# A change to a kernel

A Trainium2 kernel in Tile for eight cores. Each change is traced through the code before it is run; then its result is given, and at the end why.

## The inputs

From the reference program:

~~~python
D_MODEL = 1024
BATCH = 1
SEQ = 512
DEPTH = 1
PLE_DIM = 256
GRID_W = 64
ATTN_HEAD_DIM = 64
ATTN_HEADS = (D_MODEL // 2) // ATTN_HEAD_DIM
ATTN_KV_HEADS = ATTN_HEADS // 4
RET_HEAD_DIM = 128
RET_HEADS = (D_MODEL // 2) // RET_HEAD_DIM
ATTN_Q_W = ATTN_HEADS * ATTN_HEAD_DIM
ATTN_KV_W = ATTN_KV_HEADS * ATTN_HEAD_DIM
RET_W = RET_HEADS * RET_HEAD_DIM
IN_SPLITS = (ATTN_Q_W, ATTN_KV_W, ATTN_KV_W, RET_W, RET_W, RET_W, RET_W, D_MODEL, D_MODEL)
IN_W = ATTN_Q_W + 2 * ATTN_KV_W + 4 * RET_W + 2 * D_MODEL
D_FF = 4 * D_MODEL
Q_BLOCK = 128
RET_CHUNK = 128
ROPE_THETA = 10000.0
NORM_EPS = 1e-6
GN_EPS = 1e-5
kernel_name = "hybrid_gqa_retention_gated_encoder"
_drawn_inputs = setup_float32
def setup_float32(seed: int = 0) -> dict:
    key = jax.random.key(0)
    ks = jax.random.split(key, 20)
    f32 = jnp.float32
    def w(k, shape, fan_in):
        return jax.random.normal(k, shape, f32) * (fan_in ** -0.5)
    def gain(k, shape):
        return 1.0 + 0.05 * jax.random.normal(k, shape, f32)
    gamma0 = 1.0 - 2.0 ** (-5.0 - jnp.arange(RET_HEADS, dtype=f32))
    logit0 = jnp.log(gamma0) - jnp.log1p(-gamma0)
    decay_logit = logit0[None, None, :] + 0.05 * jax.random.normal(ks[5], (DEPTH, 2, RET_HEADS), f32)
    return {
        "x": jax.random.normal(ks[0], (BATCH, SEQ, D_MODEL), f32),
        "p": jax.random.normal(ks[1], (DEPTH, BATCH, SEQ, PLE_DIM), f32),
        "mix_norm": gain(ks[2], (DEPTH, D_MODEL)),
        "w_in": w(ks[3], (DEPTH, D_MODEL, IN_W), D_MODEL),
        "attn_q_norm": gain(ks[4], (DEPTH, ATTN_HEAD_DIM)),
        "attn_k_norm": gain(ks[6], (DEPTH, ATTN_HEAD_DIM)),
        "ret_decay_logit": decay_logit,
        "ret_norm_gain": gain(ks[7], (DEPTH, RET_W)),
        "w_attn_o": w(ks[8], (DEPTH, ATTN_Q_W, D_MODEL), ATTN_Q_W),
        "w_ret_o": w(ks[9], (DEPTH, RET_W, D_MODEL), RET_W),
        "w_out": w(ks[10], (DEPTH, D_MODEL, D_MODEL), D_MODEL),
        "mlp_norm": gain(ks[11], (DEPTH, D_MODEL)),
        "w_up": w(ks[12], (DEPTH, D_MODEL, D_FF), D_MODEL),
        "w_down": w(ks[13], (DEPTH, D_FF, D_MODEL), D_FF),
        "ple_norm": gain(ks[14], (DEPTH, D_MODEL)),
        "w_ple_gate": w(ks[15], (DEPTH, D_MODEL, D_MODEL), D_MODEL),
        "w_ple": w(ks[16], (DEPTH, PLE_DIM, D_MODEL), PLE_DIM),
        "final_norm": gain(ks[17], (D_MODEL,)),
    }
def setup_float32(seed=0):
    import zlib
    import numpy as np
    out = dict(_drawn_inputs(seed))
    spreads = {}
    factors = {'attn_q_norm': 8.0, 'attn_k_norm': 8.0, 'ret_norm_gain': 3.557, 'ple_norm': 27.29}
    for name, (base, spread) in spreads.items():
        noise = np.random.default_rng([zlib.crc32(name.encode()), seed]).standard_normal(out[name].shape)
        drawn = base * np.exp(spread * noise) if base else spread * noise
        out[name] = __import__('jax').numpy.asarray(drawn.astype(out[name].dtype))
    for name, factor in factors.items():
        out[name] = (out[name] * factor).astype(out[name].dtype)
    return out
def setup_inputs():
    return {k: jnp.asarray(v).astype(jnp.bfloat16) for k, v in setup_float32(0).items()}
~~~

## The kernel

This version passes the check below. Parts that the changes do not touch are left out, as marked.

~~~python
import ml_dtypes
import numpy as np
import concourse.bass as bass
from concourse import mybir
from concourse.kernels.custom_comms.operand import DstId, remote_transfer
from concourse.libnrt import PhysicalAddress, get_dma_mask_from_physical, logical_to_physical_core_id
G8 = [list(range(8))]
BF = mybir.dt.bfloat16
F32 = mybir.dt.float32
AF = mybir.ActivationFunctionType
ALU = mybir.AluOpType
AX = mybir.AxisListType
CORES = ("core_a", "core_b", "hbm")
def input_shard_spec():
    return {
        "p": (None, None, CORES, None),
        "w_up": (None, None, CORES),
        "w_down": (None, CORES, None),
    }
def _rope(head_dim):
    n = head_dim // 4
    freqs = (10000.0 ** (-np.arange(n, dtype=np.float32) / n)).astype(np.float32)
    row = np.repeat(np.arange(8, dtype=np.float32), 64)
    col = np.tile(np.arange(64, dtype=np.float32), 8)
    ang = np.concatenate([row[:, None] * freqs, col[:, None] * freqs], -1)
    return np.cos(ang).astype(np.float32), np.sin(ang).astype(np.float32)
def _tables():
# ... lines 28 to 42 left out
                    if it == 0:
                        sel[hf, g % 128, g // 128, p] = 1.0
    bf = ml_dtypes.bfloat16
    return (np.ascontiguousarray(ta.reshape(128, 256)), tq.reshape(256, 256).astype(bf), sel.reshape(256, 256).astype(bf), off.reshape(256, 1))
def kernel(tc, ins, outs):
    nc = tc.nc
    out = outs[0]
    ta_d, tq_d, sel_d, off_d = [nc.inline_tensor(t, name=n) for t, n in zip(_tables(), ("tab_a", "tab_q", "tab_sel", "tab_off"))]
    w_in = ins["w_in"]
    with tc.sbuf_pool(name="sb", bufs=1) as sb, tc.psum_pool(name="psp", bufs=8) as pp, \
            tc.manual_schedule(engines={mybir.EngineType.PE, mybir.EngineType.Activation, mybir.EngineType.DVE, mybir.EngineType.SP, mybir.EngineType.Pool}):
        SHARE = {"rl": "xn", "dn": "hT", "uT": "hTq", "mA": "qa", "mB": "qb", "zg0": "qn", "zg1": "dist",
                 "sm": "CT", "x1p": "ST", "yf": "junk1", "x2": "RB", "sq3": "junk0"}
        def T(shape, dt, name):
            return sb.tile(shape, dt, name=name, tag=SHARE.get(name, name))
        def PS(shape, dt, name):
            return pp.tile(shape, dt, name=name, tag="ps")
        g_rxs = [T([128, 8, 64], BF, f"g_rx{g}") for g in range(2)]
        kv_rx = T([128, 2, 512], BF, "kv_rx")
        oT_rx = T([128, 4, 64], BF, "oT_rx")
        ry_rx = T([128, 8, 32], BF, "ry_rx")
        z_rx = T([128, 4, 8, 2, 64], BF, "z_rx")
        PIECES = [(0, 2), (2, 2), (4, 2), (6, 1), (7, 1)]
        m_rx = [T([128, 8, n, 64], BF, f"m_rx{i}") for i, (_, n) in enumerate(PIECES)]
        out_rx = z_rx[:].rearrange("p a b c d -> p (a b c d)").rearrange("p (r d) -> p r d", r=8)
        shared = [t[:] for t in (kv_rx, *g_rxs, oT_rx, ry_rx, z_rx, *m_rx)]
        ones = T([128, 128], BF, "ones")
        nc.vector.memset(ones[:], 1.0)
        wz = T([128, 512], BF, "wz")
        nc.vector.memset(wz[:], 0.0)
        eps = T([128, 2], F32, "eps")
        nc.vector.memset(eps[:], 1e-6)
        ident = T([128, 128], BF, "ident")
        nc.gpsimd.affine_select(out=ident[:], in_=ones[:], compare_op=ALU.is_equal, fill=0.0, base=0,
                                pattern=[[-1, 128]], channel_multiplier=1)
        xn = T([128, 4, 1024], BF, "xn")
        gn8 = T([8, 128], BF, "gn8")
        gn16 = T([16, 128], BF, "gn16")
        nc.sync.dma_start(out=gn8[0:8, :], in_=ins["mix_norm"][0, :].rearrange("(k p) -> k p", p=128))
        for t in range(4):
            (nc.sync if t == 1 else nc.scalar).dma_start(out=xn[:, t, :], in_=ins["x"][0, t * 128:(t + 1) * 128, :])
        nc.scalar.preload_act_table_set("natural_log_exp_and_others")
        ta = T([128, 4, 2, 32], F32, "ta")
        aqk = T([128, 2, 64], BF, "aqk")
        pid = nc.sync.partition_id()
        vpid = nc.vector.partition_id()
        h = pid // 2
        hf = pid % 2
        kvh = pid // 4
        def wload(dst, col, n):
            nc.sync.dma_start(out=dst, in_=w_in[0, :, bass.ds(col, n)].rearrange("(k p) n -> p k n", p=128))
        wA = T([128, 8, 192], BF, "wA")
        wload(wA[:, :, 0:64], pid * 64, 64)
        wload(wA[:, :, 64:128], kvh * 64 + 512, 64)
        wload(wA[:, :, 128:192], kvh * 64 + 640, 64)
        nc.sync.dma_start(out=ta[:], in_=ta_d[:, :].rearrange("p (a b c) -> p a b c", a=4, b=2))
        nc.sync.dma_start(out=aqk[:, 0, :], in_=ins["attn_q_norm"][0, :].partition_broadcast(128))
        nc.sync.dma_start(out=aqk[:, 1, :], in_=ins["attn_k_norm"][0, :].partition_broadcast(128))
        dl = T([128, 2], BF, "dl")
        nc.sync.dma_start(out=dl[:], in_=ins["ret_decay_logit"][0, :, bass.ds(h, 1)].rearrange("a b -> (a b)").partition_broadcast(128))
        off = T([128, 1], F32, "off")
        nc.sync.dma_start(out=off[:], in_=off_d[bass.ds(hf * 128, 128), :])
        sel = T([128, 2, 128], BF, "sel")
        nc.sync.dma_start(out=sel[:], in_=sel_d[bass.ds(hf * 128, 128), :].rearrange("p (a b) -> p a b", a=2))
        wR = T([128, 8, 256], BF, "wR")
        wload(wR[:, :, 0:128], h * 128 + 1280, 128)
# ... lines 109 to 111 left out
        tqb = T([128, 2, 2, 64], BF, "tqb")
        nc.sync.dma_start(out=tqb[:], in_=tq_d[bass.ds(hf * 128, 128), :].rearrange("p (a b c) -> p a b c", a=2, b=2))
        wQ = T([128, 8, 256], BF, "wQ")
        wload(wQ[:, :, 0:128], h * 128 + 768, 128)
        wload(wQ[:, :, 128:256], h * 128 + 2304, 128)
        rgn = T([128, 128], BF, "rgn")
        nc.sync.dma_start(out=rgn[:], in_=ins["ret_norm_gain"][0, bass.ds(h * 128, 128)].partition_broadcast(128))
        xo = T([64, 1024], BF, "xo")
        nc.sync.dma_start(out=xo[:], in_=ins["x"][0, bass.ds(pid * 64, 64), :])
        wao = T([128, 4, 1024], BF, "wao")
        for j in range(4):
            nc.sync.dma_start(out=wao[:, j, :], in_=ins["w_attn_o"][0, :, :].rearrange("(r j p) n -> j r p n", r=8, j=4)[j])
        wro = T([128, 4, 1024], BF, "wro")
        wout = T([128, 8, 1024], BF, "wout")
        wup = T([128, 8, 512], BF, "wup")
        wdn = T([128, 4, 1024], BF, "wdn")
        wpg = T([128, 8, 1024], BF, "wpg")
        wpl = T([128, 2, 1024], BF, "wpl")
        pn = T([64, 256], BF, "pn")
        fgb = T([128, 512], BF, "fgb")
        def kload(dst, src, i, n, gate=None):
            if gate is not None:
                nc.vector.tensor_copy(out=dst[0:1, i, 0:1], in_=gate)
            nc.sync.dma_start(out=dst[:, i:i + n, :], in_=src[0, i * 128:(i + n) * 128, :].rearrange("(k p) n -> p k n", p=128))
        def load_wout(i, gate=None):
            g, hh = i // 2, i % 2
            dst = wout[:].rearrange("p (b k g) n -> p b g k n", b=2, g=2)[:, hh, g]
            if gate is not None:
                nc.vector.tensor_copy(out=dst[0:1, 0, 0:1], in_=gate)
            nc.sync.dma_start(out=dst, in_=ins["w_out"][0].rearrange("(b k g p) n -> b g p k n", b=2, g=2, p=128)[hh, g])
        for i, n in enumerate(("mlp_norm", "ple_norm")):
            nc.gpsimd.dma_start(out=gn16[i * 8:8 + i * 8, :], in_=ins[n][0, :].rearrange("(k p) -> k p", p=128))
        ident2 = T([128, 128], BF, "ident2")
        nc.gpsimd.tensor_scalar(out=ident2[:], in0=ident[:], scalar1=2.0, scalar2=None, op0=ALU.mult)
        pair = T([128, 128], F32, "pair")
        for a in range(2):
            nc.gpsimd.tensor_copy(out=pair[:, a * 64:a * 64 + 64], in_=ident[:, 0:64])
            nc.gpsimd.tensor_tensor(out=pair[:, a * 64:a * 64 + 64], in0=pair[:, a * 64:a * 64 + 64], in1=ident[:, 64:128], op=ALU.add)
        mhalf = T([128, 64], F32, "mhalf")
        nc.gpsimd.memset(mhalf[:], -0.5)
        def rsqrt_pool(dst, src, n, p=128):
            nc.gpsimd.tensor_tensor(out=dst, in0=src, in1=mhalf[0:p, 0:n], op=ALU.pow)
        def rsqrt_act(dst, src, scale):
            nc.scalar.activation(out=dst, in_=src, func=AF.Ln, scale=scale, bias=eps[:, 0:1])
            nc.scalar.activation(out=dst, in_=dst, func=AF.Exp, scale=-0.5)
        dist = T([128, 1024], F32, "dist")
        for a in range(2):
            nc.gpsimd.iota(dist[:, a * 512:a * 512 + 512].rearrange("p (b c d) -> p b c d", b=2, c=8), pattern=[[-256, 2], [64, 8], [1, 32]], base=-32 * a,
                           channel_multiplier=-1, allow_small_or_imprecise_dtypes=True)
        vv = T([128, 4, 65], BF, "vv")
        nc.gpsimd.memset(vv[:, :, 64:65], 1.0)
        qkT = T([65, 2, 512], BF, "qkT")
        nc.gpsimd.memset(qkT[64:65, 1, :], 1.0)
        def warm(n):
            pw = PS([128, 512], F32, "warm_ps")
            for i in range(n):
                nc.tensor.matmul(pw[:], ones[:], wz[:], start=True, stop=True)
        warm(7)
        with tc.collective(replica_groups=G8, shared_outs=shared, sems=5 + 4 + len(PIECES) + 4) as cc:
            sems = list(cc.sems)
            def send(dst, src, **kw):
                s = sems.pop(0)
                inc = cc.remote_dma_broadcast_einops(dst, src, remote_sem=s, **kw)
                cc.wait_inc(s, inc, acquire=[dst])
            def share2(dst, src):
                sem = sems.pop(0)
                for arm in tc.SwitchCoreId([mybir.EngineType.Pool], n=512):
                    rank = arm.logical % 8
                    transfers = []
                    for i, r in enumerate((rank, rank ^ 1)):
                        to = logical_to_physical_core_id(arm.logical - rank + r, arm.node_id_4, trn_type="TRN2")
                        pa = PhysicalAddress.from_phys(to)
                        mask = get_dma_mask_from_physical(arm.pa.phys, to)
                        mask = sum(1 << e for e in [e for e in range(16) if mask >> e & 1][i * 8:i * 8 + 8])
                        transfers.append(remote_transfer(dst_ids=[DstId(rid=pa.rid, pnc=pa.pnc)], dma_engine_mask=mask, remote_sem=sem.sem,
                                                         src=src, dst=dst[:, rank % 2]))
                    cc.remote_dma_fused(transfers)
                cc.wait_inc(sem, 16, acquire=[dst])
            QUARTER = [(slice(c * 64, c * 64 + 64), slice(e * 256, e * 256 + 256)) for e in range(2) for c in range(2)]
            def gather0(dst, src):
                four = [sems.pop(0) for _ in range(4)]
                for arm in tc.SwitchCoreId([mybir.EngineType.Pool], n=512):
                    rank = arm.logical % 8
# ... lines 195 to 197 left out
                    mask = sum(1 << e for e in [e for e in range(16) if mask >> e & 1][:8])
                    for i, sem in enumerate(four):
                        c2, ch = QUARTER[i]
                        cc.remote_dma(dst[c2, rank, ch], src[c2, ch], remote_sem=sem, pid=pa.pnc, routing_id=pa.rid, dma_engine_mask=mask)
                    if rank == 0:
                        for i, sem in enumerate(four):
                            c2, ch = QUARTER[i]
                            cc.wait_inc(sem, 64, acquire=[dst[c2, :, ch]])
            gf = T([128, 24], F32, "gf")
            gps = PS([128, 8], BF, "gps")
# ... lines 208 to 213 left out
            def sq_act(t):
                nc.scalar.activation(out=junk[0][:], in_=xn[:, t, :], func=AF.Square, accum_out=ss1[:, t:t + 1])
            def sq_dve(t):
                nc.vector.scalar_tensor_tensor(out=junk[1][:], in0=xn[:, t, :], scalar=1.0, in1=xn[:, t, :], op0=ALU.mult,
                                               op1=ALU.mult, accum_out=ss1[:, t:t + 1])
            def xT(kt):
                ps = PS([128, 512], BF, "xT_ps")
                for t in range(4):
                    nc.tensor.transpose(ps[:, t * 128:(t + 1) * 128], xn[:, t, kt * 128:(kt + 1) * 128], ident[:])
                if kt % 3 == 0:
                    nc.scalar.activation(out=hT[:, kt, :], in_=ps[:], func=AF.Copy, scale=gf[:, kt:kt + 1])
                else:
                    nc.vector.tensor_scalar(out=hT[:, kt, :], in0=ps[:], scalar1=gf[:, kt:kt + 1], scalar2=None, op0=ALU.mult)
            warm(4)
            sq_act(0)
            sq_dve(1)
# ... lines 230 to 233 left out
            rsqrt_act(rstd1[:], ss1[:], 1.0 / 1024)
            warm(2)
            CT = T([128, 4, 2, 64], F32, "CT")
            ST = T([128, 4, 2, 64], F32, "ST")
            def tabA():
                for i in range(2):
                    g1 = aqk[:, i, 0:32].unsqueeze(1).broadcast_to([128, 4, 32])
                    g2 = aqk[:, i, 32:64].unsqueeze(1).broadcast_to([128, 4, 32])
                    nc.vector.tensor_tensor(out=CT[:, :, i, 0:32], in0=ta[:, :, 0, :], in1=g1, op=ALU.mult)
                    nc.gpsimd.tensor_tensor(out=CT[:, :, i, 32:64], in0=ta[:, :, 0, :], in1=g2, op=ALU.mult)
                    nc.vector.scalar_tensor_tensor(out=ST[:, :, i, 0:32], in0=ta[:, :, 1, :], scalar=-1.0, in1=g2, op0=ALU.mult, op1=ALU.mult)
                    nc.gpsimd.tensor_tensor(out=ST[:, :, i, 32:64], in0=ta[:, :, 1, :], in1=g1, op=ALU.mult)
            sqj = T([128, 4, 2, 64], F32, "sqj")
            ssq = T([128, 4, 2], F32, "ssq")
# ... lines 248 to 253 left out
            def projA(t):
                ps = psA[t]
                for kt in range(8):
                    nc.tensor.matmul(ps[:], hT[:, kt, t * 128:(t + 1) * 128], wA[:, kt, :], start=(kt == 0), stop=(kt == 7))
            def statA(t):
                nc.scalar.activation(out=sqj[:, t], in_=psA[t][:, 0:128].rearrange("p (a d) -> p a d", a=2), func=AF.Square, scale=rstd1[:, t:t + 1])
            def sumA(hh):
                s2 = slice(hh * 2, hh * 2 + 2)
                nc.vector.tensor_reduce(out=ssq[:, s2], in_=sqj[:, s2], axis=AX.X, op=ALU.add)
            def normA(hh):
                s2 = slice(hh * 2, hh * 2 + 2)
                rsqrt_act(rqk[:, s2], ssq[:, s2], 1.0 / 64)
                nc.vector.tensor_tensor(out=rqk[:, s2], in0=rqk[:, s2], in1=rstd1[:, s2].unsqueeze(2).broadcast_to([128, 2, 2]), op=ALU.mult)
                for t in (hh * 2, hh * 2 + 1):
                    nc.vector.tensor_tensor(out=qn[:, t], in0=psA[t][:, 0:128].rearrange("p (a d) -> p a d", a=2),
                                            in1=rqk[:, t].unsqueeze(2).broadcast_to([128, 2, 64]), op=ALU.mult)
            def evacV(t):
                nc.scalar.activation(out=vv[:, t, 0:64], in_=psA[t][:, 128:192], func=AF.Copy, scale=rstd1[:, t:t + 1])
            def ropeA(hh):
                s2 = slice(hh * 2, hh * 2 + 2)
                nc.vector.tensor_tensor(out=qa[:, s2], in0=qn[:, s2], in1=CT[:, s2], op=ALU.mult)
                nc.vector.tensor_tensor(out=qb[:, s2, :, 0:32], in0=qn[:, s2, :, 32:64], in1=ST[:, s2, :, 0:32], op=ALU.mult)
                nc.vector.tensor_tensor(out=qb[:, s2, :, 32:64], in0=qn[:, s2, :, 0:32], in1=ST[:, s2, :, 32:64], op=ALU.mult)
                nc.vector.tensor_tensor(out=qr[:, s2], in0=qa[:, s2], in1=qb[:, s2], op=ALU.add)
            def transA(hh):
                pt = PS([64, 2, 256], BF, "qkT_ps")
                for t2 in range(2):
                    t = hh * 2 + t2
                    for a in range(2):
                        nc.tensor.transpose(pt[:, a, t2 * 128:(t2 + 1) * 128], qr[:, t, a, :], ident[:])
                nc.vector.tensor_copy(out=qkT[0:64, :, hh * 256:(hh + 1) * 256], in_=pt[:])
# ... lines 285 to 289 left out
            def rope128(dst, a, b, src, tab, n):
                half = lambda ap, i: ap[:, :, i * 64:(i + 1) * 64]
                c2 = tab[:, :, 0, :].unsqueeze(2).broadcast_to([128, n, 2, 64])
                nc.vector.tensor_tensor(out=a.rearrange("p t (a d) -> p t a d", a=2), in0=src.rearrange("p t (a d) -> p t a d", a=2), in1=c2, op=ALU.mult)
# ... lines 294 to 298 left out
            def projK(it):
                ps = psK[it] = PS([128, 256], F32, "K_ps")
                for kt in range(8):
                    nc.tensor.matmul(ps[:], hTq[:, kt, it * 4:(it + 1) * 4, :].rearrange("p s r -> p (s r)"), wR[:, kt, :], start=(kt == 0), stop=(kt == 7))
            def evacK(it):
                ps = psK[it]
                r = rstdq[:, it:it + 1]
                nc.scalar.activation(out=rkf[:, it, :], in_=ps[:, 0:128], func=AF.Copy, scale=r)
                nc.scalar.activation(out=kx[:, 256 + it * 128:384 + it * 128], in_=ps[:, 128:256], func=AF.Copy, scale=r)
            def transK():
                pk = PS([128, 256], BF, "rkT_ps")
                for it in range(2):
                    nc.tensor.transpose(pk[:, it * 128:(it + 1) * 128], kr[:, it, :], ident[:])
                nc.scalar.copy(out=kx[:, 0:256], in_=pk[:])
                share2(kv_rx[:], kx[:])
            negm = T([128, 4], BF, "negm")
            PT = T([128, 4, 512], BF, "PT")
            def scoreS(t):
                ps = PS([128, 512], F32, "S_ps")
                nc.tensor.matmul(ps[:], qkT[0:64, 0, t * 128:(t + 1) * 128], qkT[0:64, 1, :], start=True, stop=True)
                nc.vector.tensor_reduce(out=negm[:, t:t + 1], in_=ps[:], axis=AX.X, op=ALU.max, negate=True)
            def rowmax(hh):
                psm = PS([1, 256], F32, "m_ps")
                for t2 in range(2):
                    t = hh * 2 + t2
                    nc.tensor.matmul(psm[:, t2 * 128:(t2 + 1) * 128], negm[:, t:t + 1], ident[:], start=True, stop=True)
                nc.scalar.copy(out=qkT[64:65, 0, hh * 256:hh * 256 + 256], in_=psm[:])
# ... lines 326 to 347 left out
            def transO():
                pst = PS([64, 512], BF, "oT_ps")
                for t in range(4):
                    nc.tensor.transpose(pst[:, t * 128:(t + 1) * 128], on[:, t, :], ident[:])
                nc.scalar.copy(out=oT[:], in_=pst[:])
                send(oT_rx[:], oT[:], rearrange="R (j p) (S f) -> S (R p) j f", sizes={"j": 4, "p": 16})
# ... lines 354 to 358 left out
            def decay_a():
                nc.scalar.activation(out=da[:], in_=dl[:], func=AF.Abs)
                nc.scalar.activation(out=da[:], in_=da[:], func=AF.Exp, scale=-1.0)
                nc.scalar.activation(out=da[:], in_=da[:], func=AF.Ln, bias=1.0)
            def decay():
                nc.vector.scalar_tensor_tensor(out=lg[:], in0=dl[:], scalar=0.0, in1=da[:], op0=ALU.min, op1=ALU.subtract)
                nc.vector.tensor_scalar(out=cst[:, 0:1], in0=off[:], scalar1=-1.0, scalar2=None, op0=ALU.mult)
                nc.vector.scalar_tensor_tensor(out=cst[:, 1:2], in0=lg[:, 0:1], scalar=-1.0, in1=lg[:, 1:2], op0=ALU.mult, op1=ALU.subtract)
                nc.vector.tensor_tensor(out=cst[:, 2:3], in0=cst[:, 0:1], in1=lg[:, 1:2], op=ALU.mult)
                nc.gpsimd.tensor_scalar(out=dw[:], in0=dist[:], scalar1=cst[:, 0:1], scalar2=cst[:, 1:2], op0=ALU.min, op1=ALU.mult)
                nc.gpsimd.tensor_scalar(out=dist[:], in0=dist[:], scalar1=lg[:, 0:1], scalar2=None, op0=ALU.mult)
            rgnh = T([128, 128], F32, "rgnh")
            def decay2():
                nc.gpsimd.tensor_tensor(out=dw[:], in0=dist[:], in1=dw[:], op=ALU.add)
            def decay_exp():
                nc.scalar.activation(out=Dm[:].rearrange("p a b -> p (a b)"), in_=dw[:], func=AF.Exp, bias=cst[:, 2:3])
            hTq = T([128, 8, 8, 32], BF, "hTq")
            vhf = vpid % 2
            def copyQ(i):
                nc.vector.tensor_copy(out=hTq[:, i * 4:(i + 1) * 4], in_=hT[:, i * 4:(i + 1) * 4, :].rearrange("p k (s r) -> p k s r", s=8)[:, :, :, bass.ds(vhf * 32, 32)])
# ... lines 379 to 382 left out
            def splitR():
                nc.vector.tensor_copy(out=rhl[:, :, 0], in_=rstd1[:])
                nc.vector.tensor_tensor(out=rhl[:, :, 1], in0=rstd1[:], in1=rhl[:, :, 0], op=ALU.subtract)
            def statQ():
                psr = PS([128, 2, 2], F32, "rq_ps")
                for it in range(2):
                    for tt in range(2):
                        nc.tensor.matmul(psr[:, it, :], sel[:, tt, :], rhl[:, it * 2 + tt, :], start=(tt == 0), stop=(tt == 1))
                nc.vector.tensor_reduce(out=rstdq[:], in_=psr[:], axis=AX.X, op=ALU.add)
            psQ = {}
            def projQ(it):
                ps = psQ[it] = PS([128, 256], F32, "Q_ps")
                for kt in range(8):
                    nc.tensor.matmul(ps[:], hTq[:, kt, it * 4:(it + 1) * 4, :].rearrange("p s r -> p (s r)"), wQ[:, kt, :], start=(kt == 0), stop=(kt == 7))
            def evacQ(it):
                ps = psQ[it]
                nc.scalar.activation(out=rqf[:, it, :], in_=ps[:, 0:128], func=AF.Copy, scale=rstdq[:, it:it + 1])
                nc.scalar.activation(out=rgf[:, it, :], in_=ps[:, 128:256], func=AF.Copy, scale=rstdq[:, it:it + 1])
# ... lines 401 to 404 left out
            def transQ():
                pq = PS([128, 256], BF, "rqT_ps")
                for it in range(2):
                    nc.tensor.transpose(pq[:, it * 128:(it + 1) * 128], qr2[:, it, :], ident[:])
                nc.vector.tensor_copy(out=rqT[:], in_=pq[:])
            RS = T([128, 4, 256], BF, "RS")
            def scoreR(j2):
                ps = PS([128, 2, 256], F32, "R_ps")
                for j in range(2):
                    jt = j2 * 2 + j
                    nc.tensor.matmul(ps[:, j, :], kv_rx[:, j2, j * 128:(j + 1) * 128], rqT[:], start=True, stop=True)
                nc.vector.tensor_tensor(out=RS[:, j2 * 2:j2 * 2 + 2, :], in0=ps[:], in1=Dm[:, j2 * 2:j2 * 2 + 2, :], op=ALU.mult)
# ... lines 417 to 425 left out
            def silu_a():
                nc.gpsimd.tensor_scalar(out=rgnh[:], in0=rgn[:], scalar1=0.5, scalar2=None, op0=ALU.mult)
                nc.gpsimd.tensor_tensor(out=rgh[:], in0=rgf[:], in1=rgnh[:].unsqueeze(1).broadcast_to([128, 2, 128]), op=ALU.mult)
            def silu_b():
                nc.scalar.activation(out=thg[:], in_=rgf[:], func=AF.Tanh, scale=0.5)
                nc.vector.scalar_tensor_tensor(out=gsl[:], in0=thg[:], scalar=1.0, in1=rgh[:], op0=ALU.add, op1=ALU.mult)
            psY = []
            def retY():
                psy = PS([128, 2, 128], F32, "y_ps")
                psY.append(psy)
                for it in range(2):
                    for jt in range(4):
                        nc.tensor.matmul(psy[:, it, :], RS[:, jt, it * 128:(it + 1) * 128], kv_rx[:, jt // 2, 256 + jt % 2 * 128:384 + jt % 2 * 128], start=(jt == 0), stop=(jt == 3))
# ... lines 439 to 447 left out
            def retN():
                psy = psY[0]
                for it in range(2):
                    nc.vector.scalar_tensor_tensor(out=ryn[:, it, :], in0=psy[:, it, :], scalar=mv[:, it, 0:1], in1=gsl[:, it, :],
                                                   op0=ALU.subtract, op1=ALU.mult)
            def retD():
                for it in range(2):
                    nc.vector.tensor_scalar(out=dgy[:, it, :], in0=ident[:], scalar1=grs[:, it:it + 1], scalar2=None, op0=ALU.mult)
            def transY():
                psyt = PS([128, 256], F32, "yT_ps")
                for it in range(2):
                    nc.tensor.matmul(psyt[:, it * 128:(it + 1) * 128], ryn[:, it, :], dgy[:, it, :], start=True, stop=True)
                nc.vector.tensor_copy(out=ryT[:], in_=psyt[:])
                send(ry_rx[:], ryT[:], rearrange="R p (S f) -> S p R f")
            dg = T([128, 4, 128], BF, "dg")
            RB = T([128, 512], F32, "RB")
            tg = T([128, 2, 512], BF, "tg")
            ev = lambda ap, g: ap.rearrange("p (a b) f -> p a b f", b=2)[:, :, g, :]
            def rowBg():
                for t in range(4):
                    nc.vector.tensor_scalar(out=dg[:, t, :], in0=ident[:], scalar1=rstd1[:, t:t + 1], scalar2=None, op0=ALU.mult)
            def rowB():
                RBp = PS([128, 512], F32, "RB_ps")
                for t in range(4):
                    nc.tensor.matmul(RBp[:, t * 128:(t + 1) * 128], ones[:], dg[:, t, :], start=True, stop=True)
                nc.scalar.copy(out=RB[:], in_=RBp[:])
            psG = [None, None]
            def sendG(g):
                send(g_rxs[g][:], tg[:, g, :], rearrange="R p (S f) -> S p R f")
            def projG(g, half):
                if half == 0:
                    psG[g] = PS([128, 512], F32, "G_ps")
                ps = psG[g]
                for kt in range(half * 4, half * 4 + 4):
                    nc.tensor.matmul(ps[:], wG[:, kt, g * 128:(g + 1) * 128], hT[:, kt, :], start=(kt == 0), stop=(kt == 7))
            zgs = [T([128, 512], F32, f"zg{g}") for g in range(2)]
            def gateZ(g):
                nc.vector.tensor_tensor(out=zgs[g][:], in0=psG[g][:], in1=RB[:], op=ALU.mult)
            def gateT(g):
                nc.scalar.activation(out=tg[:, g, :], in_=zgs[g][:], func=AF.Tanh, scale=0.5)
                sendG(g)
            def gps2():
                gp = PS([128, 16], BF, "gps2")
                nc.tensor.transpose(gp[:], gn16[:], ident[0:16, 0:16])
                nc.vector.tensor_copy(out=gf[:, 8:24], in_=gp[:])
            copyQ(0)
            copyQ(1)
# ... lines 495 to 527 left out
            rope128(kr[:], ka[:], kb[:], rkf[:], tqb[:], 2)
            kload(wro, ins["w_ret_o"], 0, 2, kr[0:1, 1, 0:1])
            projQ(0)
            scoreS(0)
# ... lines 532 to 534 left out
            transK()
            kload(wro, ins["w_ret_o"], 2, 2, kx[0:1, 0:1])
            for i in range(3):
                load_wout(i)
            kload(wup, ins["w_up"], 0, 4)
            scoreS(3)
            evacQ(0)
# ... lines 542 to 565 left out
            retD()
            transY()
            transO()
            gateZ(1)
            gateT(1)
            pxo = PS([128, 8, 64], BF, "xoT_ps")
            for kt in range(8):
                nc.tensor.transpose(pxo[:, kt, :], xo[:, kt * 128:(kt + 1) * 128], ident[0:64, 0:64])
            warm(3)
            xoT = T([128, 8, 64], BF, "xoT")
            nc.scalar.copy(out=xoT[:], in_=pxo[:])
            mg = T([128, 8, 64], BF, "mg")
            mA = T([128, 8, 64], F32, "mA")
            mB = T([128, 2, 4, 64], F32, "mB")
            pr = [PS([128, 4, 64], F32, f"Br_ps{i}") for i in range(2)]
            pa = [PS([128, 4, 64], F32, f"Ba_ps{i}") for i in range(2)]
            load_wout(3, ryT[0:1, 0:1])
            kload(wup, ins["w_up"], 4, 4)
            warm(3)
            for g in range(2):
                for m4 in range(4):
                    m = m4 * 2 + g
                    for kt in range(4):
                        nc.tensor.matmul(pr[g][:, m4, :], wro[:, kt, m * 128:(m + 1) * 128],
                                         ry_rx[:, kt * 2:kt * 2 + 2, :].rearrange("p a r -> p (a r)"), start=(kt == 0), stop=(kt == 3))
                for m4 in range(4):
                    m = m4 * 2 + g
                    for kt in range(4):
                        nc.tensor.matmul(pa[g][:, m4, :], wao[:, kt, m * 128:(m + 1) * 128], oT_rx[:, kt, :], start=(kt == 0), stop=(kt == 3))
                nc.vector.scalar_tensor_tensor(out=mB[:, g], in0=g_rxs[g][:, 4:8], scalar=1.0, in1=pr[g][:], op0=ALU.add, op1=ALU.mult)
                nc.vector.scalar_tensor_tensor(out=ev(mA[:], g), in0=g_rxs[g][:, 0:4], scalar=1.0, in1=pa[g][:], op0=ALU.add, op1=ALU.mult)
                nc.vector.tensor_tensor(out=ev(mg[:], g), in0=ev(mA[:], g), in1=mB[:, g], op=ALU.add)
            gh = T([128, 8], F32, "gh")
            nc.vector.tensor_scalar(out=gh[:], in0=gf[:, 8:16], scalar1=0.5, scalar2=None, op0=ALU.mult)
            pc = [PS([128, 2, 64], F32, f"C_ps{i}") for i in range(4)]
            z = T([128, 8, 64], BF, "z")
            x1 = T([128, 8, 64], F32, "x1")
            sq1 = T([128, 8, 64], BF, "sq1")
            for m in range(8):
                nc.tensor.matmul(pc[m // 2][:, m % 2, :], ident2[:], xoT[:, m, :], start=(m % 2 == 0), stop=False)
            for k4 in range(2):
                for m in range(8):
                    for kt in range(k4, 8, 2):
                        nc.tensor.matmul(pc[m // 2][:, m % 2, :], wout[:, kt, m * 128:(m + 1) * 128], mg[:, kt, :], start=False, stop=(kt == 7 and m % 2 == 1))
                    if k4 == 1 and m % 2 == 1:
                        i = m // 2
                        nc.vector.tensor_tensor(out=z[:, m - 1:m + 1, :], in0=pc[i][:], in1=gh[:, m - 1:m + 1].unsqueeze(2).broadcast_to([128, 2, 64]), op=ALU.mult)
                        send(z_rx[:, i], z[:, i * 2:i * 2 + 2], repeat="R p k f -> S p R k f")
            for i in range(4):
                sl = slice(i * 2, i * 2 + 2)
                nc.scalar.activation(out=sq1[:, sl], in_=pc[i][:], func=AF.Square, scale=0.5)
                nc.scalar.mul(out=x1[:, sl], in_=pc[i][:], mul=0.5)
            nc.sync.dma_start(out=pn[:], in_=ins["p"][0, 0, :, :])
            for i in range(2):
                kload(wdn, ins["w_down"], i * 2, 2, z[0:1, 7, 0:1])
            for i in range(2):
                nc.sync.dma_start(out=fgb[i * 64:(i + 1) * 64, :], in_=ins["final_norm"][i * 512:(i + 1) * 512].partition_broadcast(64))
            for i in range(4):
                kload(wpg, ins["w_ple_gate"], i * 2, 2, z[0:1, 7, 0:1])
            kload(wpl, ins["w_ple"], 0, 2, z[0:1, 7, 0:1])
            r1sq = T([128, 64], F32, "r1sq")
            def stat1():
                ps1 = PS([128, 64], F32, "ss1_ps")
                for kt in range(8):
                    nc.tensor.matmul(ps1[:], ones[:], sq1[:, kt, :], start=(kt == 0), stop=(kt == 7))
                nc.vector.tensor_scalar(out=r1sq[:], in0=ps1[:], scalar1=1.0 / 1024, scalar2=1e-6, op0=ALU.mult, op1=ALU.add)
                nc.vector.reciprocal(out=r1sq[:], in_=r1sq[:])
            pu = [PS([128, 512], F32, f"u_ps{d}") for d in range(4)]
            uT = T([128, 4, 512], BF, "uT")
            rl = T([128, 4, 512], F32, "rl")
            def up(i, d):
                for k2 in range(2):
                    kt = i * 2 + k2
                    nc.tensor.matmul(pu[d][:].rearrange("p (r f) -> p r f", r=8), wup[:, kt, d * 128:(d + 1) * 128], z_rx[:, i, :, k2, :],
                                     start=(kt == 0), stop=(kt == 7))
            def relu2(d):
                nc.scalar.activation(out=rl[:, d, :], in_=pu[d][:], func=AF.Relu)
                nc.vector.tensor_tensor(out=uT[:, d, :], in0=rl[:, d, :], in1=rl[:, d, :], op=ALU.mult)
            warm(4)
            for i in range(2):
                for d in range(4):
                    up(i, d)
                if i == 0:
                    stat1()
            for d in range(4):
                up(2, d)
                up(3, d)
                relu2(d)
            for kt in range(8):
                nc.vector.tensor_scalar(out=wpg[:, kt, :], in0=wpg[:, kt, :], scalar1=gf[:, 16 + kt:17 + kt], scalar2=None, op0=ALU.mult)
            z2 = T([128, 8, 64], BF, "z2")
            sq2 = T([128, 8, 64], BF, "sq2")
            sm = T([128, 8, 64], F32, "sm")
            x1p = T([128, 8, 64], F32, "x1p")
            dn = T([128, 8, 512], BF, "dn")
            psD = [None] * 8
            def down(m, ds):
                if psD[m] is None:
                    psD[m] = PS([128, 512], F32, "d_ps")
                ps = psD[m]
                for d in ds:
                    nc.tensor.matmul(ps[:], wdn[:, d, m * 128:(m + 1) * 128], uT[:, d, :], start=(d == 0), stop=(d == 3))
                if ds[-1] == 3:
                    nc.scalar.copy(out=dn[:, m, :], in_=ps[:])
            def sendD(i):
                m0, n = PIECES[i]
                send(m_rx[i][:], dn[:, m0:m0 + n, :], rearrange="R p m (S f) -> S p R m f")
            pe_ = PS([128, 8, 64], F32, "E_ps")
            ps2 = PS([64, 1], F32, "ss2_ps")
            def reduce(i):
                m0, n = PIECES[i]
                sl = slice(m0, m0 + n)
                r1b = r1sq[:].unsqueeze(1).broadcast_to([128, n, 64])
                if i < 3:
                    nc.vector.tensor_reduce(out=sm[:, sl], in_=m_rx[i][:].rearrange("p r m f -> p m f r"), axis=AX.X, op=ALU.add)
                    nc.vector.tensor_tensor(out=sm[:, sl], in0=sm[:, sl], in1=r1b, op=ALU.mult)
                else:
                    ps = PS([128, n, 64], F32, "rs_ps")
                    for r in range(8):
                        nc.tensor.matmul(ps[:], ident[:], m_rx[i][:, r], start=(r == 0), stop=(r == 7))
                    nc.vector.tensor_tensor(out=sm[:, sl], in0=ps[:], in1=r1b, op=ALU.mult)
                nc.vector.tensor_tensor(out=z2[:, sl], in0=sm[:, sl], in1=x1[:, sl], op=ALU.add)
            def reduceA(i):
                m0, n = PIECES[i]
                sl = slice(m0, m0 + n)
                nc.scalar.activation(out=sq2[:, sl], in_=z2[:, sl], func=AF.Square)
            def gateE(i):
                m0, n = PIECES[i]
                for kt in range(m0, m0 + n):
                    for m in range(8):
                        nc.tensor.matmul(pe_[:, m, :], wpg[:, kt, m * 128:(m + 1) * 128], z2[:, kt, :], start=(kt == 0 and m == 0), stop=(kt == 7 and m == 7))
            def sumE(i):
                m0, n = PIECES[i]
                for kt in range(m0, m0 + n):
                    nc.tensor.matmul(ps2[:], sq2[:, kt, :], ones[:, 0:1], start=(kt == 0), stop=(kt == 7))
            pleh = T([128, 8, 64], BF, "pleh")
            def ple():
                ppt = PS([128, 2, 64], BF, "pT_ps")
                for kt in range(2):
                    nc.tensor.transpose(ppt[:, kt, :], pn[:, kt * 128:(kt + 1) * 128], ident[0:64, 0:64])
                pT = T([128, 2, 64], BF, "pT")
                nc.scalar.copy(out=pT[:], in_=ppt[:])
                return pT
            def ple2(pT):
                ppl = PS([128, 8, 64], F32, "ple_ps")
                for m in range(8):
                    for kt in range(2):
                        nc.tensor.matmul(ppl[:, m, :], wpl[:, kt, m * 128:(m + 1) * 128], pT[:, kt, :], start=(kt == 0), stop=(kt == 1))
                nc.scalar.mul(out=pleh[:], in_=ppl[:], mul=0.5)
            def addP():
                nc.gpsimd.tensor_tensor(out=x1p[:], in0=x1[:], in1=pleh[:], op=ALU.add)
            ALL = (0, 1, 2, 3)
            down(0, (0, 1, 2))
            down(1, (0, 1, 2))
            down(0, (3,))
            down(1, (3,))
            sendD(0)
            down(2, ALL)
            pT = ple()
            down(3, ALL)
            sendD(1)
            reduce(0)
            down(4, ALL)
            down(5, ALL)
            sendD(2)
            reduceA(0)
            reduce(1)
            ple2(pT)
            down(6, ALL)
            sendD(3)
            reduceA(1)
            down(7, ALL)
            sendD(4)
            addP()
            fg32 = T([128, 512], BF, "fg32")
            nc.gpsimd.tensor_scalar(out=fg32[:], in0=fgb[:], scalar1=32.0, scalar2=None, op0=ALU.mult)
            reduce(2)
            reduceA(2)
            gateE(0)
            gateE(1)
            sumE(0)
            reduce(3)
            reduceA(3)
            sumE(1)
            sumE(2)
            reduce(4)
            reduceA(4)
            gateE(2)
            gateE(3)
            sumE(3)
            sumE(4)
            gateE(4)
            r2 = T([64, 1], F32, "r2")
            ms2 = T([64, 1], F32, "ms2")
            ms3 = T([128, 1], F32, "ms3")
            nc.vector.tensor_scalar(out=ms2[:], in0=ps2[:], scalar1=1024e-6, scalar2=None, op0=ALU.add)
            rsqrt_pool(r2[:], ms2[:], 1, 64)
            x2 = T([128, 4, 2, 64], BF, "x2")
            nc.vector.tensor_tensor(out=x2[:].rearrange("p a b f -> p b a f"), in0=sm[:].rearrange("p (b a) f -> p b a f", b=2),
                                    in1=x1p[:].rearrange("p (b a) f -> p b a f", b=2), op=ALU.add)
            dg2 = T([64, 64], BF, "dg2")
            nc.vector.tensor_scalar(out=dg2[:], in0=ident[0:64, 0:64], scalar1=r2[:, 0:1], scalar2=None, op0=ALU.mult)
            psb = PS([128, 64], F32, "r2b_ps")
            nc.tensor.matmul(psb[:], ones[0:64, :], dg2[:], start=True, stop=True)
            esb = T([128, 8, 64], F32, "esb")
            nc.scalar.copy(out=esb[:], in_=pe_[:])
            pout = [PS([128, 2, 128], F32, f"out_ps{i}") for i in range(2)]
            for kt in range(4):
                nc.tensor.matmul(pout[kt // 2][:, kt % 2, :], x2[:, kt].rearrange("p a b -> p (a b)"), ident[:], start=(kt % 2 == 0), stop=False)
            gt = T([128, 8, 64], F32, "gt")
            gth = T([128, 8, 64], BF, "gth")
            gp = T([128, 4, 2, 64], BF, "gp")
            for hh in range(2):
                s4 = slice(hh * 4, hh * 4 + 4)
                nc.vector.tensor_tensor(out=gt[:, s4], in0=esb[:, s4], in1=psb[:].unsqueeze(1).broadcast_to([128, 4, 64]), op=ALU.mult)
                nc.scalar.activation(out=gth[:, s4], in_=gt[:, s4], func=AF.Tanh, scale=16.0)
            for hh in range(2):
                s4 = slice(hh * 4, hh * 4 + 4)
                nc.vector.tensor_tensor(out=gp[:, :, hh, :], in0=gth[:, s4], in1=pleh[:, s4], op=ALU.mult)
            warm(3)
            for kt in range(4):
                nc.tensor.matmul(pout[kt // 2][:, kt % 2, :], gp[:, kt].rearrange("p a b -> p (a b)"), ident[:], start=False, stop=(kt % 2 == 1))
            r3 = T([128, 1], F32, "r3")
            ss3 = T([128, 2], F32, "ss3")
            sq3 = T([128, 2, 256], F32, "sq3")
            yf = T([128, 2, 256], F32, "yf")
            outn = T([128, 512], BF, "outn")
            ps3 = PS([128, 1], F32, "ss3_ps")
            po = [pout[e][:].rearrange("p a b -> p (a b)") for e in range(2)]
            nc.scalar.activation(out=sq3[:, 0], in_=po[0], func=AF.Square, accum_out=ss3[:, 0:1])
            nc.scalar.activation(out=sq3[:, 1], in_=po[1], func=AF.Square, accum_out=ss3[:, 1:2])
            for e in range(2):
                nc.tensor.matmul(ps3[:], pair[:], ss3[:, e:e + 1], start=(e == 0), stop=(e == 1))
            nc.vector.tensor_tensor(out=yf[:, 0], in0=po[0], in1=fg32[:, 0:256], op=ALU.mult)
            nc.vector.tensor_scalar(out=ms3[:], in0=ps3[:], scalar1=1024e-6, scalar2=None, op0=ALU.add)
            rsqrt_pool(r3[:], ms3[:], 1)
            nc.vector.tensor_tensor(out=yf[:, 1], in0=po[1], in1=fg32[:, 256:512], op=ALU.mult)
            nc.vector.tensor_scalar(out=outn[:, 0:256], in0=yf[:, 0], scalar1=r3[:, 0:1], scalar2=None, op0=ALU.mult)
            nc.scalar.activation(out=outn[:, 256:512], in_=yf[:, 1], func=AF.Copy, scale=r3[:, 0:1])
            gather0(out_rx, outn[:])
            for i, (c2, ch) in enumerate(QUARTER):
                (nc.scalar if i == 1 else nc.sync).dma_start(out=out[0, :, i % 2 * 512 + i // 2 * 256:i % 2 * 512 + i // 2 * 256 + 256].rearrange("(r p) d -> p r d", p=64), in_=out_rx[c2, :, ch])
~~~

## The check

Each version is built for the chip and then run in the instruction-level simulator with its race detector on. The run must end, and the outputs must be finite and agree with the reference within bounds. A version can fail by a data race, a semaphore race, a deadlock, NaN or inf, wrong values, a read of memory that it has not written, or a refusal by the build. The simulator fills memory that was never written with NaN and refuses most reads of bytes that still belong to an earlier tile. Tile gives a tile its slot at its first write; tiles of one tag take their slots in the order in which the code first writes them, while other ready work may be reordered; a deadlock over slots is found when the kernel is built.

## Change 1, to the kernel above

~~~diff
--- before.py
+++ after.py
@@ -52,7 +52,7 @@
     with tc.sbuf_pool(name="sb", bufs=1) as sb, tc.psum_pool(name="psp", bufs=8) as pp, \
             tc.manual_schedule(engines={mybir.EngineType.PE, mybir.EngineType.Activation, mybir.EngineType.DVE, mybir.EngineType.SP, mybir.EngineType.Pool}):
         SHARE = {"rl": "xn", "dn": "hT", "uT": "hTq", "mA": "qa", "mB": "qb", "zg0": "qn", "zg1": "dist",
-                 "sm": "CT", "x1p": "ST", "yf": "junk1", "x2": "RB", "sq3": "junk0"}
+                 "sm": "CT", "x1p": "ST", "yf": "junk1", "x2": "RB", "sq3": "junk0", "esb": "dw", "gt": "dist", "fg32": "rgf", "outn": "thg", "gp": "gsl"}
         def T(shape, dt, name):
             return sb.tile(shape, dt, name=name, tag=SHARE.get(name, name))
         def PS(shape, dt, name):
@@ -61,11 +61,13 @@
         kv_rx = T([128, 2, 512], BF, "kv_rx")
         oT_rx = T([128, 4, 64], BF, "oT_rx")
         ry_rx = T([128, 8, 32], BF, "ry_rx")
-        z_rx = T([128, 4, 8, 2, 64], BF, "z_rx")
+        ZP = [(0, 1), (1, 1), (2, 2), (4, 2), (6, 2)]
+        z_rx = [T([128, 8, n, 64], BF, f"z_rx{i}") for i, (_, n) in enumerate(ZP)]
+        ZK = [(i, j) for i, (_, n) in enumerate(ZP) for j in range(n)]
         PIECES = [(0, 2), (2, 2), (4, 2), (6, 1), (7, 1)]
         m_rx = [T([128, 8, n, 64], BF, f"m_rx{i}") for i, (_, n) in enumerate(PIECES)]
-        out_rx = z_rx[:].rearrange("p a b c d -> p (a b c d)").rearrange("p (r d) -> p r d", r=8)
-        shared = [t[:] for t in (kv_rx, *g_rxs, oT_rx, ry_rx, z_rx, *m_rx)]
+        out_rx = T([128, 8, 512], BF, "out_rx")[:]
+        shared = [t[:] for t in (kv_rx, *g_rxs, oT_rx, ry_rx, *z_rx, *m_rx)] + [out_rx]
         ones = T([128, 128], BF, "ones")
         nc.vector.memset(ones[:], 1.0)
         wz = T([128, 512], BF, "wz")
@@ -128,7 +130,7 @@
         wpg = T([128, 8, 1024], BF, "wpg")
         wpl = T([128, 2, 1024], BF, "wpl")
         pn = T([64, 256], BF, "pn")
-        fgb = T([128, 512], BF, "fgb")
+        fgb = T([2, 512], BF, "fgb")
         def kload(dst, src, i, n, gate=None):
             if gate is not None:
                 nc.vector.tensor_copy(out=dst[0:1, i, 0:1], in_=gate)
@@ -139,10 +141,14 @@
             if gate is not None:
                 nc.vector.tensor_copy(out=dst[0:1, 0, 0:1], in_=gate)
             nc.sync.dma_start(out=dst, in_=ins["w_out"][0].rearrange("(b k g p) n -> b g p k n", b=2, g=2, p=128)[hh, g])
+        nc.gpsimd.dma_start(out=fgb[:], in_=ins["final_norm"][:].rearrange("(c d) -> c d", c=2))
         for i, n in enumerate(("mlp_norm", "ple_norm")):
             nc.gpsimd.dma_start(out=gn16[i * 8:8 + i * 8, :], in_=ins[n][0, :].rearrange("(k p) -> k p", p=128))
         ident2 = T([128, 128], BF, "ident2")
         nc.gpsimd.tensor_scalar(out=ident2[:], in0=ident[:], scalar1=2.0, scalar2=None, op0=ALU.mult)
+        half = T([2, 128], BF, "half")
+        nc.gpsimd.affine_select(out=half[:], in_=ones[0:2, :], compare_op=ALU.is_ge, fill=0.0, base=0, pattern=[[1, 128]], channel_multiplier=-64)
+        nc.gpsimd.affine_select(out=half[:], in_=half[:], compare_op=ALU.is_ge, fill=0.0, base=63, pattern=[[-1, 128]], channel_multiplier=64)
         pair = T([128, 128], F32, "pair")
         for a in range(2):
             nc.gpsimd.tensor_copy(out=pair[:, a * 64:a * 64 + 64], in_=ident[:, 0:64])
@@ -167,7 +173,7 @@
             for i in range(n):
                 nc.tensor.matmul(pw[:], ones[:], wz[:], start=True, stop=True)
         warm(7)
-        with tc.collective(replica_groups=G8, shared_outs=shared, sems=5 + 4 + len(PIECES) + 4) as cc:
+        with tc.collective(replica_groups=G8, shared_outs=shared, sems=5 + 5 + len(PIECES) + 4) as cc:
             sems = list(cc.sems)
             def send(dst, src, **kw):
                 s = sems.pop(0)
@@ -575,13 +581,15 @@
             xoT = T([128, 8, 64], BF, "xoT")
             nc.scalar.copy(out=xoT[:], in_=pxo[:])
             mg = T([128, 8, 64], BF, "mg")
-            mA = T([128, 8, 64], F32, "mA")
-            mB = T([128, 2, 4, 64], F32, "mB")
+            mA = T([128, 8, 64], BF, "mA")
+            mB = T([128, 2, 4, 64], BF, "mB")
             pr = [PS([128, 4, 64], F32, f"Br_ps{i}") for i in range(2)]
             pa = [PS([128, 4, 64], F32, f"Ba_ps{i}") for i in range(2)]
             load_wout(3, ryT[0:1, 0:1])
             kload(wup, ins["w_up"], 4, 4)
-            warm(3)
+            kload(wpl, ins["w_ple"], 0, 1)
+            nc.sync.dma_start(out=pn[:], in_=ins["p"][0, 0, :, :])
+            warm(1)
             for g in range(2):
                 for m4 in range(4):
                     m = m4 * 2 + g
@@ -610,19 +618,18 @@
                     if k4 == 1 and m % 2 == 1:
                         i = m // 2
                         nc.vector.tensor_tensor(out=z[:, m - 1:m + 1, :], in0=pc[i][:], in1=gh[:, m - 1:m + 1].unsqueeze(2).broadcast_to([128, 2, 64]), op=ALU.mult)
-                        send(z_rx[:, i], z[:, i * 2:i * 2 + 2], repeat="R p k f -> S p R k f")
+                        for j, (m0, n) in enumerate(ZP):
+                            if m0 in (m - 1, m):
+                                send(z_rx[j][:], z[:, m0:m0 + n], repeat="R p k f -> S p R k f")
             for i in range(4):
                 sl = slice(i * 2, i * 2 + 2)
                 nc.scalar.activation(out=sq1[:, sl], in_=pc[i][:], func=AF.Square, scale=0.5)
                 nc.scalar.mul(out=x1[:, sl], in_=pc[i][:], mul=0.5)
-            nc.sync.dma_start(out=pn[:], in_=ins["p"][0, 0, :, :])
             for i in range(2):
                 kload(wdn, ins["w_down"], i * 2, 2, z[0:1, 7, 0:1])
-            for i in range(2):
-                nc.sync.dma_start(out=fgb[i * 64:(i + 1) * 64, :], in_=ins["final_norm"][i * 512:(i + 1) * 512].partition_broadcast(64))
             for i in range(4):
                 kload(wpg, ins["w_ple_gate"], i * 2, 2, z[0:1, 7, 0:1])
-            kload(wpl, ins["w_ple"], 0, 2, z[0:1, 7, 0:1])
+            kload(wpl, ins["w_ple"], 1, 1, z[0:1, 7, 0:1])
             r1sq = T([128, 64], F32, "r1sq")
             def stat1():
                 ps1 = PS([128, 64], F32, "ss1_ps")
@@ -633,25 +640,26 @@
             pu = [PS([128, 512], F32, f"u_ps{d}") for d in range(4)]
             uT = T([128, 4, 512], BF, "uT")
             rl = T([128, 4, 512], F32, "rl")
-            def up(i, d):
-                for k2 in range(2):
-                    kt = i * 2 + k2
-                    nc.tensor.matmul(pu[d][:].rearrange("p (r f) -> p r f", r=8), wup[:, kt, d * 128:(d + 1) * 128], z_rx[:, i, :, k2, :],
+            def up(k2, d):
+                for kt in k2:
+                    i, j = ZK[kt]
+                    nc.tensor.matmul(pu[d][:].rearrange("p (r f) -> p r f", r=8), wup[:, kt, d * 128:(d + 1) * 128], z_rx[i][:, :, j, :],
                                      start=(kt == 0), stop=(kt == 7))
             def relu2(d):
                 nc.scalar.activation(out=rl[:, d, :], in_=pu[d][:], func=AF.Relu)
                 nc.vector.tensor_tensor(out=uT[:, d, :], in0=rl[:, d, :], in1=rl[:, d, :], op=ALU.mult)
             warm(4)
-            for i in range(2):
-                for d in range(4):
-                    up(i, d)
-                if i == 0:
-                    stat1()
             for d in range(4):
-                up(2, d)
-                up(3, d)
+                up((0,), d)
+            for d in range(4):
+                up((1,), d)
+            stat1()
+            for d in range(4):
+                up((2, 3), d)
+            for d in range(4):
+                up((4, 5, 6, 7), d)
                 relu2(d)
-            for kt in range(8):
+            def scaleG(kt):
                 nc.vector.tensor_scalar(out=wpg[:, kt, :], in0=wpg[:, kt, :], scalar1=gf[:, 16 + kt:17 + kt], scalar2=None, op0=ALU.mult)
             z2 = T([128, 8, 64], BF, "z2")
             sq2 = T([128, 8, 64], BF, "sq2")
@@ -699,6 +707,11 @@
                 for kt in range(m0, m0 + n):
                     nc.tensor.matmul(ps2[:], sq2[:, kt, :], ones[:, 0:1], start=(kt == 0), stop=(kt == 7))
             pleh = T([128, 8, 64], BF, "pleh")
+            fg32 = T([128, 512], BF, "fg32")
+            def fgain():
+                psf = PS([128, 512], F32, "fg_ps")
+                nc.tensor.matmul(psf[:], half[:], fgb[:], start=True, stop=True)
+                nc.scalar.mul(out=fg32[:], in_=psf[:], mul=32.0)
             def ple():
                 ppt = PS([128, 2, 64], BF, "pT_ps")
                 for kt in range(2):
@@ -715,6 +728,8 @@
             def addP():
                 nc.gpsimd.tensor_tensor(out=x1p[:], in0=x1[:], in1=pleh[:], op=ALU.add)
             ALL = (0, 1, 2, 3)
+            for kt in range(6):
+                scaleG(kt)
             down(0, (0, 1, 2))
             down(1, (0, 1, 2))
             down(0, (3,))
@@ -725,20 +740,21 @@
             down(3, ALL)
             sendD(1)
             reduce(0)
+            fgain()
             down(4, ALL)
             down(5, ALL)
             sendD(2)
             reduceA(0)
             reduce(1)
+            scaleG(6)
+            scaleG(7)
             ple2(pT)
             down(6, ALL)
             sendD(3)
-            reduceA(1)
             down(7, ALL)
             sendD(4)
+            reduceA(1)
             addP()
-            fg32 = T([128, 512], BF, "fg32")
-            nc.gpsimd.tensor_scalar(out=fg32[:], in0=fgb[:], scalar1=32.0, scalar2=None, op0=ALU.mult)
             reduce(2)
             reduceA(2)
             gateE(0)
@@ -755,6 +771,7 @@
             sumE(3)
             sumE(4)
             gateE(4)
+            warm(1)
             r2 = T([64, 1], F32, "r2")
             ms2 = T([64, 1], F32, "ms2")
             ms3 = T([128, 1], F32, "ms3")
~~~

### Trace

1. The hunks in order.
   - SHARE: `esb`→`dw`, `gt`→`dist`, `fg32`→`rgf`, `outn`→`thg`, `gp`→`gsl`.
   - `z_rx` becomes five tiles by `ZP`, with the map `ZK`. `out_rx` becomes its own tile in `shared`.
   - `fgb` becomes [2, 512], loaded once from the Pool queue. `half` [2, 128] is new.
   - The semaphore count goes from 5+4+5+4 to 5+5+5+4.
   - `mA` and `mB` become bf16. `wpl` is loaded in two parts, `pn` earlier, and `warm(3)` becomes `warm(1)`.
   - The z sends follow `ZP`. `up` takes a tuple of kt. `scaleG` is split 6 + 2.
   - `fgain` builds `fg32` on PE and ACT. `reduceA(1)` moves, and a `warm(1)` is added after `gateE(4)`.

2. New tags: does any later tile take bytes that still have a reader?
   - `rgf` is read by `silu_a` and `silu_b`; `fg32` is first written in `fgain`, long after.
   - `thg` is read in `silu_b`; `outn` is written at the end.
   - `gsl` is read in `retN`; `gp` is written after the tanh.
   - `dist` now has three tenants: `dist`, then `zg1` (read by `gateT(1)`), then `gt`. First writes come in that order.
   - `dw` is read by `decay_exp`; `esb` is written after `gateE(4)`.
   - No old tenant is read after its successor's first write in the printed lines. The PSUM tile held in the Python variable `gp` is named `gps2` and never passes through `T`, so SHARE does not touch it.

3. Space. The added tiles are `out_rx` at 8·512·2 = 8192 bytes and `half` at 256 bytes. The five z pieces total 8·8·64·2 = 8192 bytes, as before. Moved into other slots are 1024 (`fg32`) + 2048 (`esb`) + 2048 (`gt`) + 1024 (`outn`) + 1024 (`gp`) = 7168 bytes. If the hosts are at least that large, the growth is 1280 bytes. The declarations of `rgf`, `thg`, `gsl` and `dw` are left out, so no total can be formed.

4. z sends. At m = 1 the test `m0 in (m - 1, m)` is `m0 in (0, 1)`, so pieces 0 and 1 go. At m = 3, (2, 3) sends piece 2; at m = 5, piece 3; at m = 7, piece 4. That makes five sends, each after the `z[:, m-1:m+1]` write it reads. For piece 1 the source is `z[:, 1:2]`, [128, 1, 64], and the destination is [128, 8, 1, 64], which fits "R p k f -> S p R k f".

5. Semaphores. The pops are `share2` 1, the two g sends 2, oT 1, ry 1 (five); z 5; `PIECES` 5; `gather0` 4. The sum is 19 and `sems=5 + 5 + len(PIECES) + 4` is 19. Each is popped once, so no wait can be met by another send's increments. The pops happen while the program is written, hence alike on every core.

6. `up`. `ZK` = (0,0), (1,0), (2,0), (2,1), (3,0), (3,1), (4,0), (4,1). For kt = 3 the operand is `z_rx[2][:, :, 1, :]`, the second column of piece (2, 2), which is z column 3. For kt = 7 it is piece 4, column 1. Calls for each d run kt 0, then 1, then 2–3, then 4–7: start only at kt 0, stop at 7. Four groups stay open at once, but each `pu[d]` is a full 2 KiB bank. The Trainium skill's PSUM page says a first matmul clears bits over its own bank and quadrants, so `stat1` in another tile cannot disturb them.

7. PSUM slots. First writes run `pc0..3`, `pw`, `pu0..3`, `ss1`, the same sequence as before, so the wait of `pu3` on `pc0` is still met by ACT and DVE work that precedes `relu2`. `psf` is one extra tile between `psD[3]` and `psD[4]`. Its matmul needs only `half` and `fgb`, and its reader on ACT follows the `down(3)` copy. The late `pw` comes after `pe_`, `ps2` and the two `rs_ps`; then come `psb`, two `pout` and `ps3`. Even with strict rotation `ps3` would wait on `pe_`, which the `esb` copy frees earlier. No cycle forms.

8. `half` and `fgain`. The first select keeps i − 64p ≥ 0; the second keeps 63 − i + 64p ≥ 0. Row 0 is one for i in 0..63 and row 1 for i in 64..127. `half` is a bf16 SBUF operand on Pool, which is legal. Are the rows of the product the old broadcast? `psf[i, d]` = `fgb[i // 64, d]`, and the old lines put `final_norm[i*512:(i+1)*512]` on partitions i·64 onward: equal. The product is exact and scaling by 32 is exact in bf16. N = 512 fp32 fills one bank. Does the inner `half` of `rope128` collide? It is local to that function, as is the parameter of `projG`.

9. bf16 `mA` and `mB`. Each product is rounded once, then summed into `mg`, which was bf16 already. Neither is an accumulator. The added error is of the size of `mg`'s own rounding.

10. Moved loads. `wpl[:, 0]` is loaded ungated, and `wpl[:, 1]` after the gate copy into `wpl[0:1, 1, 0:1]`; `ple2` reads both after the two DMAs. `pn` is written whole before `ple()`. `fgb` has its one writer on the Pool queue.

11. `scaleG`. kt 0..5 run before `down(0)`, 6 and 7 after `reduce(1)`. `gateE(2)` reads kt 4 and 5, `gateE(3)` reads 6 and `gateE(4)` reads 7, all written later in the code than their scaling. Each kt is scaled exactly once. DVE reaches `scaleG(6)` after `reduce(1)`, which waits on remote sends issued after `down(3)`; none of those needs kt 6. `reduceA(1)` on ACT now follows the `down(7)` copy and still precedes `sumE(1)`.

12. `out_rx`. Core 0: four quarters, each from 8 ranks, with `cc.wait_inc(sem, 64, ...)` covering `dst[c2, :, ch]`; the four quarters tile all 128 partitions and 512 columns, so every byte read by the output DMA is written. What of ranks 1–7? The waits stand under `if rank == 0`, while the final `dma_start` is outside any arm. On those ranks the source formerly held z data, and now holds bytes that nothing printed writes, so NaN may be copied into their own `out`.

13. Does step 12 reach the check? Those ranks' `out` was z data before and could not have agreed with the reference, yet that version passes, so the comparison cannot rest on their copies. No compute instruction reads `out_rx`; only a DMA moves it. The gather's destination address is in left-out lines, so this closes on the passing result rather than on a printed line, and remains the open risk.

14. Weighing. Semaphore counts, slot orders, z indices and the gain matmul all agree with their readers. The riskiest new access is the output DMA's read of the dedicated `out_rx`; on core 0 it is closed by `cc.wait_inc(sem, 64, acquire=[dst[c2, :, ch]])`. On the other ranks it could be met as an unwritten read or a NaN, if the check looks there. Second is the unseen space total. The forecast is a pass.

Verdict before the run: it passes the check (chance of passing: 69 in 100).

### Result

The version read memory that it had not written, or went out of bounds.

~~~text
concourse.bass_interp.WorkerFailure: Worker process crashed during simulation: 2 (exit code 1), 3 (exit code 1), 4 (exit code 1), 5 (exit code 1), 6 (exit code 1), 7 (exit code 1), 8 (exit code 1)
Worker 2 raised RuntimeError: Attempt to read data for sbuf tensor out_rx_117 (id: 21) accessed memory that's uninitialized
(The other workers' errors are in this exception's `raised`, and on stderr.)
~~~

## Trying a fix

Step 12 found it: workers 2 to 8 are ranks 1 to 7, whose output `dma_start` reads `out_rx_117`, a tile that nothing writes there. `out_rx = T([128, 8, 512], BF, "out_rx")[:]` is at fault; the source must again be the bytes that the z sends fill everywhere.

~~~diff
--- before.py
+++ after.py
@@ -63,10 +63,11 @@
         ry_rx = T([128, 8, 32], BF, "ry_rx")
         ZP = [(0, 1), (1, 1), (2, 2), (4, 2), (6, 2)]
-        z_rx = [T([128, 8, n, 64], BF, f"z_rx{i}") for i, (_, n) in enumerate(ZP)]
+        z_all = T([128, 4096], BF, "z_rx")
+        z_rx = [z_all[:, m0 * 512:(m0 + n) * 512].rearrange("p (r k f) -> p r k f", r=8, k=n) for m0, n in ZP]
         ZK = [(i, j) for i, (_, n) in enumerate(ZP) for j in range(n)]
         PIECES = [(0, 2), (2, 2), (4, 2), (6, 1), (7, 1)]
         m_rx = [T([128, 8, n, 64], BF, f"m_rx{i}") for i, (_, n) in enumerate(PIECES)]
-        out_rx = T([128, 8, 512], BF, "out_rx")[:]
-        shared = [t[:] for t in (kv_rx, *g_rxs, oT_rx, ry_rx, *z_rx, *m_rx)] + [out_rx]
+        out_rx = z_all[:].rearrange("p (r d) -> p r d", r=8)
+        shared = [t[:] for t in (kv_rx, *g_rxs, oT_rx, ry_rx, z_all, *m_rx)]
         ones = T([128, 128], BF, "ones")
         nc.vector.memset(ones[:], 1.0)
@@ -621,5 +622,5 @@
                         for j, (m0, n) in enumerate(ZP):
                             if m0 in (m - 1, m):
-                                send(z_rx[j][:], z[:, m0:m0 + n], repeat="R p k f -> S p R k f")
+                                send(z_rx[j], z[:, m0:m0 + n], repeat="R p k f -> S p R k f")
             for i in range(4):
                 sl = slice(i * 2, i * 2 + 2)
~~~

The five views take 512, 512, 1024, 1024 and 1024 elements, all 4096 of `z_all`, so every rank's output DMA reads written bytes. Space falls by 8192 bytes per partition. Core 0's gather again overwrites bytes that `up` read, but all `up` matmuls precede the sends of `dn` that the other ranks need before gathering, as in the passing kernel. The size-1 dimension in a rearranged view and an order error hidden by the crash remain small risks. Chance of passing: 87 in 100.

The patched version passed the check.

The run confirms that every core's output DMA now reads written bytes and that the views and reused tile bring no race in the simulator; the patched version was not run on a chip. The patch cures the unwritten read. It gives up the separate `out_rx` tile, so the gather again reuses the z bytes. Ranks 1 to 7 copy z data as in the passing kernel, so their own outputs are written bytes but still not the result.

## Why change 1 failed

The check's own rule decides: a DMA's read of SBUF bytes never written fails. `cc.wait_inc` executes and writes nothing, so it cannot make bytes written. Before the change the z sends filled on every core the bytes that `out_rx` viewed.

On a chip the DMA would copy whatever lay there into outputs that were not right before either. Only the checker objects.

The trace in hindsight. Step 12 found the fault: "now holds bytes that nothing printed writes". Step 13 then closed it on "that version passes, so the comparison cannot rest on their copies" and "only a DMA moves it". That answered a question about output values. It assumed, unchecked, that a DMA read is exempt from the check's rule on unwritten memory, which applies whatever is compared later. The printed `if rank == 0:` beside the unconditional `dma_start` lines, with the old `out_rx` view of `z_rx`, was enough to forecast the failure.

Step 13 was right that the gather's address is in left-out lines, but it fell back on the passing result too soon. The `rank == 0` wait for 64 in the printed lines, likely 8 from each of 8 senders, already points to one receiver.

Step 14 ranked this read as the riskiest and still treated it as something met only "if the check looks there". Step 3's "If the hosts are at least that large" was never established; the failing version was built and reached the simulator, which shows that the space sufficed.

Step 7 has a slip that did not matter. Its last count leaves out the `warm(3)` that stands before the closing `pout` matmuls. In strict rotation that warm tile would reuse the slot of `pe_`, and `ps3` would wait on `ps2`, not on `pe_`. Both are read by earlier instructions, the `esb` copy and the `ms2` add, so there is still no cycle.

To carry over. When a receive buffer that was a view of an already filled tile becomes its own tile, check on every core that something writes it before any unconditional read, a DMA out included; whether the copied values matter is a separate question.
